# A change to a kernel

A Trainium2 kernel in raw Bass. Each change is traced through the code before it is run; then its result is given, and at the end why.

## The inputs

From the reference program:

~~~python
D_MODEL = 1024
BATCH = 1
SEQ = 256
DEPTH = 2
GRID_W = 64
CTX_LEN = 256
HEAD_DIM = 64
ROPE_THETA = 10000.0
NORM_EPS = 1e-6
NEG_INF = -1e30
A_HEADS = 4
A_KV_HEADS = 2
WINDOW = 128
A_BLOCK = 128
SSD_HEADS = 4
SSD_HEAD_DIM = 64
SSD_GROUPS = 2
SSD_STATE = 64
SSD_CHUNK = 128
SSD_CONV = 4
LRU_WIDTH = 256
LRU_BLOCKS = 4
LRU_BLOCK_DIM = LRU_WIDTH // LRU_BLOCKS
LRU_CONV = 4
LRU_C = 8.0
D_HEADS = 4
D_KV_HEADS = 2
Q_BLOCK = 128
N_EXPERTS = 64
N_EXPERT_GROUPS = 8
TOPK_GROUPS = 4
TOP_K = 8
EXPERT_HIDDEN = 256
SHARED_HIDDEN = 256
ROUTED_SCALE = 2.5
MOE_BLOCK = 128
A_Q = A_HEADS * HEAD_DIM
A_KV = A_KV_HEADS * HEAD_DIM
SSD_INNER = SSD_HEADS * SSD_HEAD_DIM
SSD_BC = SSD_GROUPS * SSD_STATE
SSD_CONV_CH = SSD_INNER + 2 * SSD_BC
D_Q = D_HEADS * HEAD_DIM
D_KV = D_KV_HEADS * HEAD_DIM
IN_SPLITS = (A_Q, A_KV, A_KV,
             SSD_INNER, SSD_INNER, SSD_BC, SSD_BC, SSD_HEADS, SSD_HEADS,
             LRU_WIDTH, LRU_WIDTH,
             D_Q, D_KV, D_KV)
~~~

The reference program's inputs, by name, type and shape:

~~~text
x: float32 [1, 256, 1024]
c: float32 [1, 1024]
ctx: float32 [1, 256, 1024]
c_ctx: float32 [1024]
w_ada: float32 [2, 1024, 6144]
b_ada: float32 [2, 6144]
g_mix_pre: float32 [2, 1024]
g_mix_post: float32 [2, 1024]
g_ffn_pre: float32 [2, 1024]
g_ffn_post: float32 [2, 1024]
w_in: float32 [2, 1024, 2312]
w_out: float32 [2, 1024, 1024]
a_sink: float32 [2, 4]
ssd_conv_w: float32 [2, 4, 512]
ssd_conv_b: float32 [2, 512]
ssd_dt_bias: float32 [2, 2, 4]
ssd_a_log: float32 [2, 2, 4]
ssd_d: float32 [2, 4]
ssd_norm: float32 [2, 256]
lru_conv_w: float32 [2, 4, 256]
lru_conv_b: float32 [2, 256]
lru_w_a: float32 [2, 2, 4, 64, 64]
lru_b_a: float32 [2, 2, 256]
lru_w_i: float32 [2, 2, 4, 64, 64]
lru_b_i: float32 [2, 2, 256]
lru_lambda: float32 [2, 2, 256]
d_q_norm: float32 [2, 64]
d_k_norm: float32 [2, 64]
router_w: float32 [2, 1024, 64]
router_bias: float32 [2, 64]
exp_w_gate: float32 [2, 64, 1024, 256]
exp_w_up: float32 [2, 64, 1024, 256]
exp_w_down: float32 [2, 64, 256, 1024]
sh_w_gate: float32 [2, 1024, 256]
sh_w_up: float32 [2, 1024, 256]
sh_w_down: float32 [2, 256, 1024]
~~~

## The kernel

This version passes the check below. Parts that the changes do not touch are left out, as marked.

~~~python
from contextlib import ExitStack
import concourse.bass as bass
from concourse import mybir
F32 = mybir.dt.float32
BF16 = mybir.dt.bfloat16
I32 = mybir.dt.int32
U32 = mybir.dt.uint32
ALU = mybir.AluOpType
ACT = mybir.ActivationFunctionType
AX = mybir.AxisListType.X
P = 128
DM = 1024
SEQ = 256
CTX = 256
T = CTX + SEQ
NT = T // P
# ... lines 17 to 19 left out
NE = 64
TOPK = 8
HID = 256
SLOTS = 64
# ... lines 24 to 28 left out
LRU_C = 8.0
C_A, C_Z, C_XBC, C_DT, C_LRU, C_D = 0, 512, 768, 1280, 1288, 1800
# ... lines 31 to 37 stand in the diff
for _n, _w in CONST:
    COFF[_n] = _o
    _o += _w
CKEEP = COFF["triS"]
def build(nc, I, out):
    ctx = ExitStack()
    with ctx:
        arena = ctx.enter_context(nc.sbuf_tensor("arena", [P, 53200], F32))
# ... lines 46 to 51 left out
        def at(off, *shape):
            n = 1
            for s in shape:
                n *= s
            v = arena[:, off:off + n]
            if len(shape) == 1:
                return v
            names = "abcd"[:len(shape)]
            return v.rearrange("p (" + " ".join(names) + ") -> p " + " ".join(names),
                               **{k: s for k, s in zip(names[1:], shape[1:])})
        def at16(off, *shape):
            n = 1
            for s in shape:
                n *= s
            v = arena[:, off:off + (n + 1) // 2].bitcast(BF16)
            if len(shape) == 1:
                return v
            names = "abcd"[:len(shape)]
            return v.rearrange("p (" + " ".join(names) + ") -> p " + " ".join(names),
                               **{k: s for k, s in zip(names[1:], shape[1:])})
# ... lines 72 to 76 left out
        rPROJ = region(9284)
        rXC = region(2048)
        rXT = region(1536)
        rC = region(CKEEP)
# ... lines 81 to 83 left out
        rMisc = region(300)
        X = at(rX, NT, DM)
        H = at(rH, NT, DM)
# ... lines 87 to 89 left out
        ring = [rRING + 6144 * k for k in range(3)]
# ... lines 91 to 117 left out
        PTB = [at(rPROJ + 5152 + 1536 + 512 * k, 512) for k in range(2)]
        JUNK = at(rXC, DM)
        OTMP = [at(rXC + 1024 + 512 * k, 512) for k in range(2)]
        IDENT = at(rC + COFF["ident"], P)
        TRIU = at(rC + COFF["triU"], P)
        TRIL = at(rC + COFF["triL"], P)
        IOTA = at(rC + COFF["iota"], P)
# ... lines 125 to 130 stand in the diff
        SSDN = at(o, 256); o += 256
        GQK = at(o, 6, HD); o += 384
        RW = at(o, 8, NE); o += 512
        RB = at(o, NE); o += 64
# ... lines 135 to 162 left out
        MX = at(o + 236, 3, 4)
        CT2 = CT
# ... lines 165 to 170 stand in the diff
        SEL = at(o, NT, NE); o += 256
        TOP = at(o, NT, NG, 8); o += 256
        MR = at(o, NT, NE); o += 256
        CI = at(o, NT, NE); o += 256
        GG = at(o, NT, NE); o += 256
        KV = at16(o, NT, NE, 3); o += 384
# ... lines 177 to 181 left out
        CNT = at(o, NE); o += 64
        NB = at(o, NE); o += 64
        PEND = at(o, NE); o += 64
        PST = at(o, NE); o += 64
        LE = at(o, NE); o += 64
# ... lines 187 to 213 stand in the diff
        SGT = at(rMOD + 1536, T)
        assert o <= rXT + 1536
        KV_DVE = 4
        DG = at(rHT, NT, TOPK - KV_DVE, P)
        YK = [at(rRING + 8192 * k, TOPK, DM) for k in range(2)]
# ... lines 219 to 225 stand in the diff
            s = ctx.enter_context(nc.semaphore(name))
            sems.append(s)
            return s
        sp_land = [sem(f"sp_land{k}") for k in range(3)]
# ... lines 230 to 246 left out
        pool_hr = sem("pool_hr")
        pool_g = [sem("pool_g0"), sem("pool_g1")]
        pool_s = [sem("pool_s0"), sem("pool_s1")]
        pool_go = sem("pool_go")
# ... lines 251 to 273 left out
        pe_rk = sem("pe_rk")
        pe_row = sem("pe_row")
# ... lines 276 to 282 stand in the diff
        pe_pv = sem("pe_pv")
        a_ss = sem("a_ss")
# ... lines 285 to 303 left out
        a_pt = sem("a_pt")
        a_so = sem("a_so")
# ... lines 306 to 312 stand in the diff
        a_fs = sem("a_fs")
        v_q = sem("v_q")
        v_ada = sem("v_ada")
        v_m64 = sem("v_m64")
# ... lines 317 to 322 stand in the diff
        v_u = sem("v_u")
        v_ld = sem("v_ld")
# ... lines 325 to 343 left out
        v_sel = sem("v_sel")
        v_eb = sem("v_eb")
# ... lines 346 to 351 stand in the diff
        v_yk = sem("v_yk")
        v_dg = sem("v_dg")
# ... lines 354 to 373 left out
        with nc.Block() as block:
            @block.sync
            def _(sp):
                for t in range(2):
                    sp.dma_start(X[:, t, :], I["ctx"][0, t * P:(t + 1) * P, :]).then_inc(sp_land[0], 16)
                    sp.dma_start(X[:, 2 + t, :], I["x"][0, t * P:(t + 1) * P, :]).then_inc(sp_land[0], 16)
                sp.dma_start(at(rC, CKEEP), I["consts"][:, 0:CKEEP]).then_inc(sp_land[1], 16)
                sp.dma_start(CRAW, I["consts"][:, CKEEP:CW].rearrange("p (a b) -> p a b", a=3)).then_inc(sp_land[1], 16)
                sp.dma_start(HC[:, 0, :], I["c_ctx"].rearrange("(p c) -> p c", c=8)).then_inc(sp_land[2], 16)
                sp.dma_start(HC[:, 1, :], I["c"][0].rearrange("(p c) -> p c", c=8)).then_inc(sp_land[2], 16)
                sp.wait_ge(sp_land[0], 64)
            @block.scalar
            def _(act):
                act.wait_ge(sp_land[2], 32)
                act.activation(SILC, HC.rearrange("p s c -> p c s"), ACT.Silu).then_inc(a_z, 1)
                act.wait_ge(a_z, 1)
            @block.vector
            def _(dve):
                dve.wait_ge(sp_land[1], 32)
                dve.tensor_copy(IDB, IDENT).then_inc(v_q, 1)
# ... lines 394 to 411 left out
        for l in range(DEPTH):
          last = l == DEPTH - 1
          TS = (2, 3) if last else (0, 1, 2, 3)
          NTS = len(TS)
          T0 = TS[0]
# ... lines 417 to 424 left out
          with nc.Block() as block:
            @block.sync
            def _(sp):
# ... lines 428 to 430 left out
                for n in range(N_STATIC):
# ... lines 432 to 434 left out
                    if n < P_PROJ:
                        sp.dma_start(at(ring[k], 8, 512), w_ada[:, :, n * 512:(n + 1) * 512]).then_inc(sp_land[k], 16)
                    elif n == P_PROJ:
                        sp.dma_start(at(ring[k], 8, 264)[:, :, 0:256], w_in[:, :, C_Z:C_Z + 256]).then_inc(sp_land[k], 16)
                        sp.dma_start(at(ring[k], 8, 264)[:, :, 256:264], w_in[:, :, C_DT:C_DT + 8]).then_inc(sp_land[k], 16)
                    elif n < P_ADA2:
                        c0 = (C_LRU, C_XBC, C_A, C_D)[n - P_PROJ - 1]
                        sp.dma_start(at(ring[k], 8, 512), w_in[:, :, c0:c0 + 512]).then_inc(sp_land[k], 16)
                    elif n < P_OUT:
                        w, c0 = ada2_width[n - P_ADA2], 2 * DM + 768 * (n - P_ADA2)
                        sp.dma_start(at(ring[k], 8, w), w_ada[:, :, c0:c0 + w]).then_inc(sp_land[k], 16)
                    elif n < P_SH:
                        sp.dma_start(at(ring[k], 8, 512), w_out[:, :, (n - P_OUT) * 512:(n - P_OUT + 1) * 512]).then_inc(sp_land[k], 16)
                    else:
                        w = at(ring[k], 2, 8, HID)
                        sp.dma_start(w[:, 0], lay("sh_w_gate", l).rearrange("(p c) n -> p c n", c=8)).then_inc(sp_land[k], 16)
                        sp.dma_start(w[:, 1], lay("sh_w_up", l).rearrange("(p c) n -> p c n", c=8)).then_inc(sp_land[k], 16)
                        sp.dma_start(at(ring[k] + 4096, 2, DM), lay("sh_w_down", l).rearrange("(c p) n -> p c n", c=2)).then_inc(sp_land[k], 16)
                eg = I["exp_w_gate"].rearrange("l e k n -> (l e) k n")
# ... lines 454 to 467 stand in the diff
                    sp.sem_inc(sp_go, 1)
                    sp.wait_ge(pe_gu, used + 1)
                    sp.sem_inc(sp_go, 1)
                    load_up(i * 3 + (3 + u), u)
                    sp.wait_ge(pe_dn, used + 1)
                    sp.sem_inc(sp_go, 1)
# ... lines 474 to 483 left out
                for k in range(3):
                    sp.wait_ge(sp_land[k], base_land[k] + 48 * ((NE - 1 - k) // 3 + 1))
                pairs = sp.value_load(NPR[0:1, 0:1], min_val=1, max_val=MAXB // 2 + 1)
                for u in range(2):
                    sp.wait_ge(pool_s[u], pairs * 16 + 16)
                sp.wait_ge(pe_dn, pairs * 2 + 1)
                sp.sem_inc(sp_go, 1)
                sp.wait_ge(pe_gu, pairs * 2 + 2)
# ... lines 492 to 497 left out
            def _(pool):
# ... lines 499 to 505 left out
                if last:
                    pool.memset(QKV["D"][:, 0:T0, 0:256], 0.0).then_inc(pool_dq, 1)
# ... lines 508 to 544 left out
                for j in range(4):
                    rows = RAD2[32 * j:32 * j + 2]
                    pool.dma_start(raw[j], rows[:, 0:960].rearrange("s (n w) -> s n w", n=5)).then_inc(pool_raw, 16)
                    pool.dma_start(raw_end[j], rows[:, 960:1024]).then_inc(pool_raw, 16)
# ... lines 549 to 555 left out
                pool.wait_ge(v_yn, NTS)
# ... lines 557 to 559 left out
                pool.wait_ge(v_x, NTS)
                pool.dma_start(MOD[:, 2, S0:], row_bcast(fin[3][S0:])).then_inc(pool_gate2, 16)
# ... lines 562 to 590 stand in the diff
                        pool.indirect_dma_start(out=yrows, out_offset=bass.IndirectOffsetOnAxis(ap=SIXS[u], axis=0),
# ... lines 592 to 599 stand in the diff
                pool.dma_reset(all_sems)
            @block.scalar
            def _(act):
                EPSC = COLS[:, 4:5]
                def out_of_transposes(base, tiles):
                    for j in range(2 * len(tiles)):
                        act.wait_ge(pe_tr, base + j + 1)
                        t, hh = tiles[j // 2], j % 2
                        act.activation(HT[:, 4 * hh:4 * hh + 4, tile_of(t)],
                                       bank[j % 2 if base else 6 + j % 2][:, :].rearrange("p (c n) -> p c n", c=4), ACT.Copy).then_inc(a_tr, 1)
                for t in range(NT):
                    act.activation(H[:, t, :], X[:, t, :], ACT.Square, accum_out=SS[:, t:t + 1]).then_inc(a_ss, 1)
                act.wait_ge(a_ss, 4)
                act.activation(SSTD, SS, ACT.Sqrt, bias=EPSC, scale=1.0 / DM).then_inc(a_ss, 1)
                r = 0
                for name, rows, pat in (("lru_conv_w", 8, "j (k p) -> (j k) p"), ("lru_conv_b", 2, "(k p) -> k p"),
# ... lines 616 to 619 left out
                    act.dma_start(PR[r:r + rows, :], lay(name, l).rearrange(pat, p=P)[0:rows]).then_inc(act_pr, 16)
# ... lines 621 to 629 left out
                for d in range(2):
                    for gi, name in enumerate(("lru_w_a", "lru_w_i")):
                        src = lay(name, l)[d].rearrange("(k two) i j -> two i k j", two=2)
                        for half in range(2):
                            dst = BD[64 * half:64 * half + 64, 4 * d + 2 * gi:4 * d + 2 * gi + 2, 64 * half:64 * half + 64]
                            act.dma_start(dst, src[half]).then_inc(act_par, 16)
                            n += 1
                for dst, src in ((DTB, lay("ssd_dt_bias", l).rearrange("d h -> (d h)")),
# ... lines 638 to 640 left out
                    act.dma_start(dst, row_bcast(src)).then_inc(act_par, 16)
# ... lines 642 to 734 left out
                for j in range(6):
                    act.wait_ge(pe_qk, j + 1)
                    q0 = 0 if j % 3 == 2 else K0
                    act.activation(QT["AD"[j // 3]][:, j % 3, q0:], bank[4 + j % 4][:, q0:], ACT.Copy).then_inc(a_qk, 1)
                for u in range(NU + 2):
# ... lines 740 to 750 left out
                    if u >= 2:
# ... lines 752 to 756 left out
                        act.activation(PTB[w % 2][:, 0:nk], bank[2 + w % 2][:, 0:nk], ACT.Copy).then_inc(a_pt, 1)
                for i, t in enumerate(TS):
# ... lines 759 to 764 left out
                    act.activation(SSTD[:, t:t + 1], SSO[:, t:t + 1], ACT.Sqrt, bias=EPSC, scale=1.0 / DM).then_inc(a_so, 1)
                    act.wait_ge(v_x, i + 1)
                    act.activation(H[:, t, :], X[:, t, :], ACT.Square, accum_out=SS[:, t:t + 1]).then_inc(a_ss, 1)
                    act.wait_ge(a_ss, 6 + 2 * i)
                    act.activation(SSTD[:, t:t + 1], SS[:, t:t + 1], ACT.Sqrt, bias=EPSC, scale=1.0 / DM).then_inc(a_ss, 1)
                out_of_transposes(8, TS)
                act.wait_ge(pe_rt, 1)
                act.activation(SGT[0:64, K0:], bank[0][0:64, K0:], ACT.Sigmoid).then_inc(a_rt, 1)
                for k in range(2):
                    act.wait_ge(pe_sh, 2 * k + 1)
# ... lines 775 to 804 stand in the diff
                for i, t in enumerate(TS):
# ... lines 806 to 808 left out
                    act.activation(H[:, 0, :], YS[:, t, :], ACT.Square, accum_out=SS[:, t:t + 1]).then_inc(a_fs, 1)
                act.wait_ge(a_fs, NTS)
                act.activation(SSTD[:, T0:], SS[:, T0:], ACT.Sqrt, bias=EPSC, scale=1.0 / DM).then_inc(a_fs, 1)
            @block.tensor
            def _(pe):
                def transposes(base, tiles):
                    for j in range(2 * len(tiles)):
                        t, hh = tiles[j // 2], j % 2
                        pe.wait_ge(v_h, base // 2 + j // 2 + 1)
                        if base + j >= 2:
                            pe.wait_ge(a_tr, base + j - 1)
                        for q in range(4):
                            c = 4 * hh + q
                            src = H[:, t, c:DM:8] if base else H[:, t, c * P:(c + 1) * P]
# ... lines 823 to 843 left out
                pe.transpose(bank[5][:, 0:66], PR[0:66, :], IDENT[0:66, 0:66]).then_inc(pe_pc, 1)
# ... lines 845 to 1015 left out
                def shared_down(j):
                    t, hf = TS[j // 2], j % 2
                    if j >= 2:
                        pe.wait_ge(a_sd, j - 1)
                    for k in range(2):
                        ins = pe.matmul(bank[2 + hf][:, :], SHT[:, k, tile_of(t)], wd[:, k, hf * 512:(hf + 1) * 512], start=(k == 0), stop=(k == 1))
                    ins.then_inc(pe_sd, 1)
# ... lines 1023 to 1041 left out
                pe.transpose(bank[0][0:1, 0:P], EB[:, 0:1], IDENT).then_inc(pe_row, 1)
                pe.sem_inc(pe_gu, 1)
                pe.sem_inc(pe_dn, 1)
                for j in range(NTS - 1, NTS + 1):
                    shared_down(j)
                pe.wait_ge(v_tab, 1)
# ... lines 1048 to 1074 stand in the diff
                    pe.wait_ge(sp_land[k], e * 16 + (base_land[k] + 48 - 16 * k))
                def down(b_par, k):
                    wv = at(ring[k] + 4096, 2, DM)
                    for c in range(2):
                        for cg in range(2):
                            ins = pe.matmul(bank[2 + b_par][64 * cg:64 * cg + 64, :], HIDT[b_par][:, c, :], wv[:, c, cg * 512:(cg + 1) * 512],
# ... lines 1081 to 1098 stand in the diff
                        up(0, k, range(8), True)
# ... lines 1100 to 1110 stand in the diff
                            pe.wait_ge(v_hid, b + 1)
                            up(1 - u, k, range(5, 6), False)
# ... lines 1113 to 1116 left out
                        with pe.Else():
                            with pe.If(slot == 1):
# ... lines 1119 to 1125 stand in the diff
                        pe.wait_ge(a_y, b + 1)
                        with pe.If(slot_now == 0):
# ... lines 1128 to 1134 left out
                pe.wait_ge(v_hid, pairs * 2 + 1)
                pe.sem_inc(pe_go, 1)
                pe.wait_ge(a_y, pairs * 2 + 2)
                pe.sem_inc(pe_go, 1)
# ... lines 1139 to 1148 left out
            def _(dve):
# ... lines 1150 to 1156 left out
                for t in range(NT):
                    dve.tensor_scalar(H[:, t, :], X[:, t, :], RSTD[:, t:t + 1], None, ALU.mult).then_inc(v_h, 1)
# ... lines 1159 to 1285 left out
                for i, t in enumerate(TS):
# ... lines 1287 to 1300 left out
                    ds = slice(dirs[0], dirs[-1] + 1)
# ... lines 1302 to 1365 left out
                for i, t in enumerate(TS):
# ... lines 1367 to 1371 left out
                    for hf in range(2):
# ... lines 1373 to 1375 left out
                        ins = dve.tensor_tensor(X[:, t, c], X[:, t, c], OTMP[hf], ALU.add)
                    ins.then_inc(v_x, 1)
                    dve.wait_ge(a_ss, 7 + 2 * i)
                    link(dve.reciprocal(RSTD[:, t:t + 1], SSTD[:, t:t + 1]))
                    dve.wait_ge(pool_mod2, 32)
# ... lines 1381 to 1386 stand in the diff
                dve.memset(BASE, 0.0).then_inc(v_pcl, 1)
                dve.memset(TAB, NE - 1).then_inc(v_pcl, 1)
                dve.wait_ge(v_pcl, 6)
                link(dve.tensor_scalar(KV[:, :, :, 0], KV[:, :, :, 0], COLS[:, 0:1], None, ALU.add))
                for t in range(NT):
                    link(dve.memset(KV[:, t, :, 1], float(P * t)))
                dve.wait_ge(pe_rtt, 1)
                sc, bi, sel, gr, ci, gg = (v[:, T0:] for v in (SC, BI, SEL, GR, CI, GG))
                dve.tensor_copy(sc, bank[1][:, 64 * T0:256].rearrange("p (t e) -> p t e", t=NTS)).then_inc(v_sc, 1)
# ... lines 1396 to 1419 left out
                dve.tensor_copy(SELB[:, T0:], sel).then_inc(v_sel, 1)
# ... lines 1421 to 1439 left out
                dve.tensor_scalar(EB[:, 0:1], EB[:, 1:2], float(NE - 1), None, ALU.min).then_inc(v_eb, 1)
# ... lines 1441 to 1445 left out
                link(dve.tensor_scalar(NBH[0:1, :], PEND[0:1, NE - 1:NE], 0.5, 0.25, ALU.mult, ALU.add))
                link(dve.tensor_copy(NPR, NBH[0:1, :]))
                dve.wait_ge(pe_row, 1)
                dve.tensor_copy(TAB[0:1, 0:P], bank[0][0:1, 0:P]).then_inc(v_tab, 1)
# ... lines 1450 to 1481 stand in the diff
                link(dve.tensor_scalar(wsum, wsum, ROUTED_SCALE, None, ALU.mult))
                link(dve.tensor_tensor(sc, sc, wsum.unsqueeze(2).broadcast_to([P, NTS, NE]), ALU.mult))
                for t in TS:
                    for k in range(TOPK):
                        link(dve.scalar_tensor_tensor(out=LE, in0=CI[:, t, :], scalar=float(k + 1), in1=SC[:, t, :],
                                                      op0=ALU.is_equal, op1=ALU.mult, accum_out=WK[:, t, k:k + 1]))
                for t in TS:
# ... lines 1489 to 1518 stand in the diff
                        dve.wait_ge(a_sd, 2 * NTS)
# ... lines 1520 to 1528 left out
                dve.wait_ge(a_fs, NTS + 1)
                link(dve.reciprocal(RSTD[:, T0:], SSTD[:, T0:]))
                dve.wait_ge(pool_gate2, 16)
                for t in TS:
                    link(dve.scalar_tensor_tensor(out=YS[:, t, :], in0=YS[:, t, :], scalar=RSTD[:, t:t + 1], in1=MOD[:, 2, t // 2, :],
                                                  op0=ALU.mult, op1=ALU.mult))
                    dve.tensor_tensor(X[:, t, :], X[:, t, :], YS[:, t, :], ALU.add).then_inc(v_end, 1)
                dve.wait_ge(v_end, NTS)
          nc.all_engine_barrier(sems_to_clear=all_sems)
        with nc.Block() as block:
            @block.sync
            def _(sp):
                for t in range(2):
                    sp.dma_start(out[0, t * P:(t + 1) * P, :], X[:, 2 + t, :]).then_inc(sp_land[0], 16)
                sp.wait_ge(sp_land[0], 32)
def host_constants():
    import numpy as np
    p = np.arange(P)[:, None]
    f = np.arange(P)[None, :]
    c = np.zeros((P, CW), np.float32)
    def put(name, v):
        c[:, COFF[name]:COFF[name] + v.shape[1]] = v
# ... lines 1551 to 1557 stand in the diff
    pos = np.arange(SEQ)
    inv = np.float32(10000.0) ** (-np.arange(0, HD // 2, 2, dtype=np.float32) / np.float32(HD // 2))
    ang = np.concatenate([(pos // 64).astype(np.float32)[:, None] * inv, (pos % 64).astype(np.float32)[:, None] * inv], axis=-1)
    for name, v in (("cos", np.cos(ang)), ("sin", np.sin(ang))):
        put(name, v.astype(np.float32).reshape(2, P, 32).transpose(1, 0, 2).reshape(P, 64))
    cols = np.zeros((P, 16), np.float32)
    pp = np.arange(P)
    cols[:, 0] = pp + 1
    cols[:, 1] = pp
# ... lines 1567 to 1572 stand in the diff
PARAMS = 16 * (8 + 6 + 6 + 1)
# ... lines 1574 to 1590 left out
~~~

## The check

Each version is built for the chip and then run in the instruction-level simulator with its race detector on. The run must end, and the outputs must be finite and agree with the reference within bounds. A version can fail by a data race, a semaphore race, a deadlock, NaN or inf, wrong values, a read of memory that it has not written, or a refusal by the build. The simulator fills memory that was never written with NaN and refuses most reads of bytes that still belong to an earlier tile.

## Change 1, to the kernel above

~~~diff
--- before.py
+++ after.py
@@ -31,7 +31,7 @@
 MAXB = (T * TOPK + NE * (SLOTS - 1)) // SLOTS
 TABN = 144
 CONST = [("ident", 128), ("triU", 128), ("triL", 128), ("iota", 128), ("cos", 64), ("sin", 64),
-         ("cols", 16), ("triS", 128), ("negL", 128), ("negU", 128)]
+         ("cols", 16), ("dup4", 128), ("dup2", 128), ("triS", 128), ("negL", 128), ("negU", 128)]
 CW = sum(w for _, w in CONST)
 COFF = {}
 _o = 0
@@ -125,6 +125,8 @@
         COS = at(rC + COFF["cos"], 2, 32)
         SIN = at(rC + COFF["sin"], 2, 32)
         COLS = at(rC + COFF["cols"], 16)
+        DUP4 = at(rC + COFF["dup4"], P)
+        DUP2 = at(rC + COFF["dup2"], P)
         CRAW = at(rH, 3, P)
         IDB, NEGL, NEGU, TRISB, ONESB = (at16(rB16 + 64 * k, P) for k in range(5))
         o = rPar
@@ -165,6 +167,7 @@
         HC = at(rMisc + 256, 2, 8)
         SILC = at(rMisc + 272, 8, 2)
         YS = at(rPROJ, NT, DM)
+        HP = at(rPROJ, NT, DM)
         o = rPROJ + 4096
         SC = at(o, NT, NE); o += 256
         BI = at(o, NT, NE); o += 256
@@ -187,27 +190,28 @@
         RROW = at(o, P); o += 128
         WSUM = at(o, NT); o += 4
         EB = at(o, 4); o += 4
-        OH = [at16(o + 256 * k, NT, P) for k in range(2)]; o += 512
+        OH = at16(o, NT, P); o += 256
         XG = [at(o + 512 * k, 512) for k in range(2)]; o += 1024
-        HS = at(o, 256); o += 256
+        HS = at(o, P); o += P
+        HIDB = at(o, P); o += P
         assert o <= rPROJ + 9284, o - rPROJ
-        HIDB = at(rMisc, 256)
         o = rXC
-        XGT = [at(o + 512 * k, 4, 2, SLOTS) for k in range(2)]; o += 1024
+        XGT = [at(o + 512 * k, 8, SLOTS) for k in range(2)]; o += 1024
         YSB = [at(o + 512 * k, 512) for k in range(2)]; o += 1024
         o = rXT
         HIDT = [at(o + 128 * k, 2, SLOTS) for k in range(2)]; o += 256
         SIXT = arena[:, o:o + TABN].bitcast(U32); o += TABN
         SIXS = [arena[:, o + k:o + k + 1].bitcast(U32) for k in range(2)]; o += 2
-        GIX = [arena[:, o + k:o + k + 1].bitcast(U32) for k in range(2)]; o += 2
+        GIX = arena[:, o:o + 4].bitcast(U32); o += 4
         TAB = arena[0:1, o:o + TABN].bitcast(I32); o += TABN
         TABP = arena[0:1, o:o + NE].bitcast(I32); o += NE
         NPR = arena[0:1, o:o + 1].bitcast(I32); o += 1
         NBH = at(o, 1); o += 1
-        RR = at(o, 4); o += 4
+        RR = at(o, NT, 2); o += 8
         BASE = at(o, 1); o += 1
         M3 = at(o, 4); o += 4
         TK = at(o, 4); o += 4
+        VX = at(o, 8); o += 8
         ONES64 = at(o, NE); o += 64
         SHT = at(rMOD, 2, T)
         SHS = at(rMOD + 1024, T)
@@ -219,7 +223,7 @@
         bank = [ctx.enter_context(nc.psum_tensor(f"bank{k}", [P, 512], F32)) for k in range(8)]
         mod_raw = nc.dram_tensor("mod_raw", (2, 4 * DM), F32, kind="Internal").ap()
         mod_fin = nc.dram_tensor("mod_fin", (64, P), F32, kind="Internal").ap()
-        hrows = nc.dram_tensor("hrows", (2 * (T + 1), 512), F32, kind="Internal").ap()
+        hrows = nc.dram_tensor("hrows", (4 * (T + 1), 256), F32, kind="Internal").ap()
         yrows = nc.dram_tensor("yrows", (2 * (TOPK * T + 1), 512), F32, kind="Internal").ap()
         sems = []
         def sem(name):
@@ -276,7 +280,7 @@
         pe_meta = sem("pe_meta")
         pe_gu = sem("pe_gu")
         pe_dn = sem("pe_dn")
-        pe_x = sem("pe_x")
+        pe_sp = sem("pe_sp")
         pe_h = sem("pe_h")
         pe_go = sem("pe_go")
         pe_yk = sem("pe_yk")
@@ -306,7 +310,6 @@
         a_rt = sem("a_rt")
         a_sh = sem("a_sh")
         a_sd = sem("a_sd")
-        a_xe = sem("a_xe")
         a_si = sem("a_si")
         a_h = sem("a_h")
         a_y = sem("a_y")
@@ -317,6 +320,7 @@
         v_pc = sem("v_pc")
         v_pcl = sem("v_pcl")
         v_h = sem("v_h")
+        v_hp = sem("v_hp")
         v_hm = sem("v_hm")
         v_v36 = sem("v_v36")
         v_c8 = sem("v_c8")
@@ -346,6 +350,8 @@
         v_tab = sem("v_tab")
         v_oh = sem("v_oh")
         v_ix = sem("v_ix")
+        v_vx = sem("v_vx")
+        v_xt = sem("v_xt")
         v_hid = sem("v_hid")
         v_six = sem("v_six")
         v_ml = sem("v_ml")
@@ -454,14 +460,13 @@
                 eu = I["exp_w_up"].rearrange("l e k n -> (l e) k n")
                 ed = I["exp_w_down"].rearrange("l e k n -> (l e) k n")
                 def load_up(e, k):
-                    w = at(ring[k], 2, 2, 4, HID)
+                    w = at(ring[k], 2, 8 * HID)
                     for j, src in enumerate((eg, eu)):
-                        sp.dma_start(w[:, j].rearrange("p h c n -> p h (c n)"),
-                                     src[bass.ds(l * NE + e, 1)].rearrange("a (h p c) n -> p (a h) (c n)", h=2, c=4)
+                        sp.dma_start(w[:, j], src[bass.ds(l * NE + e, 1)].rearrange("a (p c) n -> p (a c n)", c=8)
                                      ).then_inc(sp_land[k], 16)
                 def load_down(e, k):
-                    sp.dma_start(at(ring[k] + 4096, 2 * DM),
-                                 ed[bass.ds(l * NE + e, 1)].rearrange("a (p c) n -> p (a c n)", c=2)).then_inc(sp_land[k], 16)
+                    sp.dma_start(at(ring[k] + 4096, 2, DM),
+                                 ed[bass.ds(l * NE + e, 1)].rearrange("a (c p) n -> p (a c) n", c=2)).then_inc(sp_land[k], 16)
                 def reload(i, u):
                     used = sp.value_load(TABP[0:1, bass.ds(i * 3 + u, 1)], min_val=0, max_val=MAXB)
                     sp.wait_ge(sp_land[u], i * 48 + (base_land[u] + 48))
@@ -562,29 +567,33 @@
                 for k in range(2):
                     pool.memset(XG[k], 0.0).then_inc(pool_clr, 1)
                 pool.wait_ge(pool_clr, 9)
-                hdst = hrows[2:2 * (T + 1), :].rearrange("(t p h) n -> t p (h n)", t=NT, h=2)
+                hdst = hrows[4:4 * (T + 1), :].rearrange("(t p h) n -> t p (h n)", t=NT, h=4)
                 for i, t in enumerate(TS):
-                    pool.wait_ge(v_h, NT + i + 1)
-                    pool.dma_start(hdst[t], H[:, t, :]).then_inc(pool_hr, 16)
+                    pool.wait_ge(v_hp, i + 1)
+                    pool.dma_start(hdst[t], HP[:, t, :]).then_inc(pool_hr, 16)
                 pool.wait_ge(pool_hr, 16 * NTS)
                 for k in range(2):
-                    pool.dma_start(hrows[k:k + 1, :], X[0:1, 0, 0:512]).then_inc(pool_s[k], 16)
+                    pool.dma_start(hrows[k:k + 1, :], X[0:1, 0, 0:256]).then_inc(pool_s[k], 16)
                 def gather(k):
-                    pool.indirect_dma_start(out=XG[k], out_offset=None, in_=hrows,
-                                            in_offset=bass.IndirectOffsetOnAxis(ap=GIX[k], axis=0),
-                                            bounds_check=2 * (T + 1) - 1, oob_is_err=False).then_inc(pool_g[k], 16)
-                for b in range(3):
-                    pool.wait_ge(v_ix, b + 1)
-                    if b >= 2:
-                        pool.wait_ge(pe_x, b - 1)
-                    gather(b % 2)
+                    for h in range(2):
+                        pool.indirect_dma_start(out=XG[k][:, 256 * h:256 * h + 256], out_offset=None, in_=hrows,
+                                                in_offset=bass.IndirectOffsetOnAxis(ap=GIX[:, 2 * k + h:2 * k + h + 1], axis=0),
+                                                bounds_check=4 * (T + 1) - 1, oob_is_err=False).then_inc(pool_g[k], 16)
+                for j in range(2):
+                    pool.wait_ge(v_ix, j + 1)
+                    for k in range(2):
+                        if j:
+                            pool.wait_ge(v_xt, k + 1)
+                        gather(k)
                 pairs = pool.value_load(NPR[0:1, 0:1], min_val=1, max_val=MAXB // 2 + 1)
                 with pool.Fori(0, pairs) as i:
                     for u in range(2):
-                        pool.wait_ge(v_ix, i * 2 + (u + 4))
-                        pool.wait_ge(pe_x, i * 2 + (u + 2))
+                        if u == 0:
+                            pool.wait_ge(v_ix, i + 3)
+                            pool.sem_inc(pool_go, 1)
+                        pool.wait_ge(v_xt, i * 2 + (u + 3))
                         pool.sem_inc(pool_go, 1)
-                        gather((u + 1) % 2)
+                        gather(u)
                         pool.wait_ge(v_six, i * 2 + (u + 1))
                         pool.wait_ge(a_y, i * 2 + (u + 3))
                         pool.sem_inc(pool_go, 1)
@@ -592,8 +601,8 @@
                                                 in_=YSB[u], in_offset=None,
                                                 bounds_check=2 * (TOPK * T + 1) - 1, oob_is_err=False
                                                 ).then_inc(pool_s[u], 16)
-                pool.wait_ge(pool_g[0], pairs * 16 + 32)
-                pool.wait_ge(pool_g[1], pairs * 16 + 16)
+                for u in range(2):
+                    pool.wait_ge(pool_g[u], pairs * 32 + 64)
                 for u in range(2):
                     pool.wait_ge(pool_s[u], pairs * 16 + 16)
                 pool.sem_inc(pool_go, 1)
@@ -775,30 +784,25 @@
                     if k:
                         act.wait_ge(v_shm, k)
                     act.activation(SHS[:, K0:], bank[2 + 2 * k][:, K0:], ACT.Silu).then_inc(a_sh, 1)
+                act.wait_ge(pool_hr, 16 * NTS)
                 for j in range(2 * NTS):
                     act.wait_ge(pe_sd, j + 1)
                     act.activation(YS[:, TS[j // 2], (j % 2) * 512:(j % 2 + 1) * 512], bank[2 + j % 2][:, :], ACT.Copy).then_inc(a_sd, 1)
                 act.sem_inc(a_y, 2)
-                def xe(b_par, val):
-                    act.wait_ge(pe_x, val)
-                    act.activation(XGT[b_par], bank[(4, 6)[b_par]][:, :].rearrange("p (c h s) -> p c h s", c=4, h=2), ACT.Copy).then_inc(a_xe, 1)
                 def silu(b_par, val, free):
                     act.wait_ge(pe_gu, val + 1)
                     if free is not None:
                         act.wait_ge(v_hid, free)
-                    act.activation(HS[64:128, :], bank[b_par][0:64, 0:HID], ACT.Silu).then_inc(a_si, 1)
+                    act.activation(HS, bank[b_par][:, 0:P], ACT.Silu).then_inc(a_si, 1)
                 act.wait_ge(v_tab, 1)
                 pairs = act.value_load(NPR[0:1, 0:1], min_val=1, max_val=MAXB // 2 + 1)
-                xe(0, 1)
-                xe(1, 2)
                 silu(0, 1, None)
                 act.preload_act_table(ACT.Silu)
                 with act.Fori(0, pairs) as i:
                     for u in range(2):
                         act.wait_ge(pe_h, i * 2 + (u + 1))
-                        act.activation(HIDT[u], bank[5][:, 0:2 * SLOTS].rearrange("p (c s) -> p c s", c=2), ACT.Copy).then_inc(a_h, 1)
+                        act.activation(HIDT[u], bank[5][:, 0:P].rearrange("p (c s) -> p c s", c=2), ACT.Copy).then_inc(a_h, 1)
                         silu(1 - u, i * 2 + (u + 2), i * 2 + (u + 1))
-                        xe(u, i * 2 + (u + 3))
                         act.wait_ge(pe_dn, i * 2 + (u + 2))
                         act.wait_ge(pool_s[u], i * 16 + 16)
                         act.activation(YSB[u], bank[2 + u][:, :], ACT.Copy).then_inc(a_y, 1)
@@ -1048,27 +1052,29 @@
                 pairs = pe.value_load(NPR[0:1, 0:1], min_val=1, max_val=MAXB // 2 + 1)
                 def expert_of(b):
                     return pe.value_load(TAB[0:1, bass.ds(b, 1)], min_val=0, max_val=NE - 1)
-                def meta(b_par, b, val_oh, val_ix):
-                    e = expert_of(b)
+                def meta(b, val_oh, val_vx):
+                    es = [expert_of(b + k) for k in range(2)]
                     pe.wait_ge(v_oh, val_oh)
+                    if val_vx is not None:
+                        pe.wait_ge(v_vx, val_vx)
+                    for t in TS:
+                        for k in range(2):
+                            ins = pe.matmul(bank[7][64 * k:64 * k + 64, 0:3], OH[:, t, 64 * k:64 * k + 64],
+                                            KV[:, t, bass.ds(es[k], 1), :].rearrange("p a c -> p (a c)"),
+                                            start=(t == T0), stop=(t == NT - 1))
+                    ins.then_inc(pe_meta, 1)
+                def spread(val_vx, val_ix):
+                    pe.wait_ge(v_vx, val_vx)
                     if val_ix is not None:
                         pe.wait_ge(v_ix, val_ix)
-                    for t in TS:
-                        ins = pe.matmul(bank[7][:, 0:3], OH[b_par][:, t, :], KV[:, t, bass.ds(e, 1), :].rearrange("p a c -> p (a c)"),
-                                        start=(t == T0), stop=(t == NT - 1))
-                    ins.then_inc(pe_meta, 1)
-                def turn_tokens(b_par, val):
-                    pe.wait_ge(pool_g[b_par], val)
-                    for c in range(4):
-                        ins = pe.transpose(bank[(4, 6)[b_par]][:, c * P:(c + 1) * P], XG[b_par][:, c:512:4], IDENT)
-                    ins.then_inc(pe_x, 1)
+                    pe.matmul(bank[7][:, 8:12], DUP4, VX[:, 0:4], start=True, stop=True)
+                    pe.matmul(bank[7][:, 12:14], DUP2, VX[:, 4:6], start=True, stop=True).then_inc(pe_sp, 1)
                 def up(b_par, k, chunks, last):
-                    wv = at(ring[k], 2, 2, 4, HID)
-                    for c8 in chunks:
-                        hh, c = c8 // 4, c8 % 4
-                        for gu in range(2):
-                            ins = pe.matmul(bank[b_par][64 * gu:64 * gu + 64, 0:HID], XGT[b_par][:, c, hh, :], wv[:, gu, hh, c, :],
-                                            start=(c8 == 0), stop=(c8 == 7))
+                    wv = at(ring[k], 2, 8, HID)
+                    for c in chunks:
+                        for nh in range(2):
+                            ins = pe.matmul(bank[b_par][64 * nh:64 * nh + 64, 0:HID].rearrange("p (g n) -> p g n", g=2), XGT[b_par][:, c, :],
+                                            wv[:, :, c, P * nh:P * nh + P], start=(c == 0), stop=(c == 7))
                     if last:
                         ins.then_inc(pe_gu, 1)
                 def expert_landed(e, k):
@@ -1081,18 +1087,15 @@
                                             start=(c == 0), stop=(c == 1))
                     ins.then_inc(pe_dn, 1)
                 def turn_hidden():
-                    for c in range(2):
-                        ins = pe.transpose(bank[5][:, c * SLOTS:(c + 1) * SLOTS], HIDB[64:128, c:HID:2], IDENT[64:128, 64:128])
-                    ins.then_inc(pe_h, 1)
-                meta(0, 0, 1, None)
-                meta(1, 1, 2, 1)
-                for j in range(NTS + 1, 2 * NTS):
-                    shared_down(j)
-                turn_tokens(0, 16)
-                meta(0, 2, 3, 2)
-                turn_tokens(1, 16)
+                    pe.transpose(bank[5][:, 0:P], HIDB, IDENT).then_inc(pe_h, 1)
+                for j in range(3):
+                    meta(2 * j, j + 1, j if j else None)
+                    spread(j + 1, j if j else None)
+                    if j == 0:
+                        for q in range(NTS + 1, 2 * NTS):
+                            shared_down(q)
                 e = expert_of(0)
-                pe.wait_ge(a_xe, 1)
+                pe.wait_ge(v_xt, 1)
                 for k in range(3):
                     with pe.If(e % 3 == k):
                         expert_landed(e, k)
@@ -1100,11 +1103,14 @@
                 with pe.Fori(0, pairs) as i:
                     for u in range(2):
                         b = i * 2 + u
-                        meta(1 - u, b + 3, b + 4, b + 3)
+                        if u == 0:
+                            meta(b + 6, i + 4, i + 3)
+                        else:
+                            spread(i + 4, i + 3)
                         slot_now = None if u == 0 else slot
                         e = expert_of(b + 1)
                         slot = pe.snap(e % 3)
-                        pe.wait_ge(a_xe, b + 2)
+                        pe.wait_ge(v_xt, b + 2)
                         def up_and_turn(k):
                             expert_landed(e, k)
                             up(1 - u, k, range(0, 5), False)
@@ -1119,7 +1125,6 @@
                                 up_and_turn(1)
                             with pe.Else():
                                 up_and_turn(2)
-                        turn_tokens(u, i * 16 + 32)
                         if u == 0:
                             slot_now = pe.snap(expert_of(b) % 3)
                         pe.wait_ge(a_h, b + 1)
@@ -1381,6 +1386,9 @@
                     link(dve.scalar_tensor_tensor(out=H[:, t, :], in0=X[:, t, :], scalar=RSTD[:, t:t + 1], in1=MOD[:, 0, t // 2, :],
                                                   op0=ALU.mult, op1=ALU.mult))
                     dve.tensor_tensor(H[:, t, :], H[:, t, :], MOD[:, 1, t // 2, :], ALU.add).then_inc(v_h, 1)
+                    dve.wait_ge(v_h, NT + i + 1)
+                    dve.tensor_copy(HP[:, t, :].rearrange("p (q c d) -> p q d c", q=4, c=8),
+                                    H[:, t, :].rearrange("p (q d c) -> p q d c", q=4, c=8)).then_inc(v_hp, 1)
                 dve.memset(GS12, 1.0e30).then_inc(v_pcl, 1)
                 dve.memset(ONES64, 1.0).then_inc(v_pcl, 1)
                 dve.memset(KV[:, :, :, 0], 0.0).then_inc(v_pcl, 1)
@@ -1450,32 +1458,73 @@
                 dve.wait_ge(v_tab, 1)
                 def expert_of(b):
                     return dve.value_load(TAB[0:1, bass.ds(b, 1)], min_val=0, max_val=NE - 1)
-                def one_hot(par, b, chain):
-                    e = expert_of(b)
-                    if not (isinstance(b, int) and b == 0):
-                        dve.wait_ge(v_oh, b)
-                    chain(dve.tensor_scalar(RR[:, T0:].unsqueeze(2), GG[:, T0:, bass.ds(e, 1)], BASE[:, 0:1], None, ALU.subtract))
-                    chain(dve.tensor_scalar(BASE, BASE, float(SLOTS), None, ALU.add))
-                    dve.tensor_tensor(OH[par][:, T0:], IOTA.unsqueeze(1).broadcast_to([P, NTS, P]),
-                                      RR[:, T0:].unsqueeze(2).broadcast_to([P, NTS, P]), ALU.is_equal).then_inc(v_oh, 1)
-                def rows(par, b, six, chain):
-                    if not (isinstance(b, int) and b == 0):
-                        dve.wait_ge(v_ix, b)
+                def one_hot(b, val, chain):
+                    es = [expert_of(b + k) for k in range(2)]
+                    if val is not None:
+                        dve.wait_ge(pe_meta, val)
+                    for k in range(2):
+                        chain(dve.tensor_scalar(RR[:, T0:, k:k + 1], GG[:, T0:, bass.ds(es[k], 1)], BASE[:, 0:1], None, ALU.subtract))
+                    chain(dve.tensor_scalar(BASE, BASE, float(P), None, ALU.add))
+                    return dve.tensor_tensor(OH[:, T0:].rearrange("p t (k s) -> p t k s", k=2),
+                                             IOTA.rearrange("p (k s) -> p k s", k=2).unsqueeze(1).broadcast_to([P, NTS, 2, SLOTS]),
+                                             RR[:, T0:].unsqueeze(3).broadcast_to([P, NTS, 2, SLOTS]), ALU.is_equal).then_inc(v_oh, 1)
+                def slots(val, val_sp, chain):
+                    dve.wait_ge(pe_meta, val)
+                    if val_sp is not None:
+                        dve.wait_ge(pe_sp, val_sp)
                     chain(dve.tensor_copy(M3[:, 0:3], bank[7][:, 0:3]))
                     chain(dve.tensor_scalar(TK[:, 0:1], M3[:, 0:1], 0.0, BIG_ROW, ALU.is_equal, ALU.mult))
                     chain(dve.scalar_tensor_tensor(out=TK[:, 1:2], in0=M3[:, 0:1], scalar=M3[:, 1:2], in1=TK[:, 0:1], op0=ALU.add, op1=ALU.add))
-                    chain(dve.tensor_scalar(GIX[par], TK[:, 1:2], 2.0, COLS[:, 2:3], ALU.mult, ALU.add))
                     chain(dve.tensor_tensor(TK[:, 2:3], TK[:, 1:2], M3[:, 2:3], ALU.add))
-                    dve.tensor_scalar(six, TK[:, 2:3], 2.0, COLS[:, 2:3], ALU.mult, ALU.add).then_inc(v_ix, 1)
-                one_hot(0, 0, link)
-                one_hot(1, 1, link)
-                for b in range(3):
-                    dve.wait_ge(pe_meta, b + 1)
-                    if b == 2:
-                        dve.wait_ge(pool_g[0], 16)
-                    rows(b % 2, b, SIXT[:, b:b + 1], link)
-                    if b < 2:
-                        one_hot(b % 2, b + 2, link)
+                    chain(dve.tensor_scalar(VX[:, 0:4], COLS[:, 10:14], TK[:, 1:2], None, ALU.mult))
+                    dve.tensor_scalar(VX[:, 4:6], COLS[:, 14:16], TK[:, 2:3], None, ALU.mult).then_inc(v_vx, 1)
+                def indices(six, val, chain):
+                    dve.wait_ge(pe_sp, val)
+                    chain(dve.tensor_scalar(six, bank[7][:, 12:14], COLS[:, 2:3], None, ALU.add))
+                    dve.tensor_scalar(GIX, bank[7][:, 8:12], COLS[:, 5:6], None, ALU.add).then_inc(v_ix, 1)
+                def turn_tokens(k, val):
+                    dve.wait_ge(pool_g[k], val)
+                    dve.transpose(XGT[k].rearrange("p c (h s) -> p h c s", h=2),
+                                  XG[k].rearrange("p (h c d) -> p h c d", h=2, c=8)).then_inc(v_xt, 1)
+                one_hot(0, None, link)
+                slots(1, None, link)
+                one_hot(2, 1, link)
+                indices(SIXT[:, 0:2], 1, link)
+                slots(2, 1, link)
+                one_hot(4, 2, link)
+                for k in range(2):
+                    turn_tokens(k, 32)
+                indices(SIXT[:, 2:4], 2, link)
+                slots(3, 2, link)
+                one_hot(6, 3, link)
+                def product(par, val, hfree):
+                    dve.wait_ge(a_si, val)
+                    if hfree is not None:
+                        dve.wait_ge(pe_h, hfree)
+                    dve.tensor_tensor(HIDB, HS, bank[par][:, P:2 * P], ALU.mult).then_inc(v_hid, 1)
+                product(0, 1, None)
+                pairs = dve.value_load(NPR[0:1, 0:1], min_val=1, max_val=MAXB // 2 + 1)
+                PER = 9
+                with dve.Fori(0, pairs) as i:
+                    n = [0]
+                    def chain(ins):
+                        n[0] += 1
+                        ins.then_inc(v_ml, 1)
+                        dve.wait_ge(v_ml, i * PER + n[0])
+                    for u in range(2):
+                        b = i * 2 + u
+                        dve.wait_ge(pe_gu, b + 2)
+                        turn_tokens(u, i * 32 + 64)
+                        product(1 - u, b + 2, b + 1)
+                        if u == 0:
+                            dve.wait_ge(pool_g[1], i * 32 + 64)
+                            indices(SIXT[:, bass.ds(i * 2 + 4, 2)], i + 3, chain)
+                            slots(i + 4, i + 3, chain)
+                        else:
+                            one_hot(b + 7, i + 4, chain)
+                        dve.wait_ge(pool_s[u], i * 16 + 16)
+                        dve.tensor_copy(SIXS[u], SIXT[:, bass.ds(b, 1)]).then_inc(v_six, 1)
+                    assert n[0] == PER, n[0]
                 wsum = WSUM[:, T0:]
                 link(dve.tensor_reduce(wsum, sc, AX, ALU.add))
                 link(dve.reciprocal(wsum, wsum))
@@ -1489,30 +1538,6 @@
                     for k in range(KV_DVE, TOPK):
                         ins = dve.tensor_scalar(DG[:, t, k - KV_DVE, :], IDENT, WK[:, t, k:k + 1], None, ALU.mult)
                 ins.then_inc(v_dg, 1)
-                def product(par, val, hfree):
-                    dve.wait_ge(a_si, val)
-                    if hfree is not None:
-                        dve.wait_ge(pe_h, hfree)
-                    dve.tensor_tensor(HIDB[64:128, :], HS[64:128, :], bank[par][64:128, 0:HID], ALU.mult).then_inc(v_hid, 1)
-                product(0, 1, None)
-                pairs = dve.value_load(NPR[0:1, 0:1], min_val=1, max_val=MAXB // 2 + 1)
-                PER = 7
-                with dve.Fori(0, pairs) as i:
-                    for u in range(2):
-                        b = i * 2 + u
-                        n = [0]
-                        def chain(ins):
-                            n[0] += 1
-                            ins.then_inc(v_ml, 1)
-                            dve.wait_ge(v_ml, b * PER + n[0])
-                        dve.wait_ge(pe_meta, b + 4)
-                        dve.wait_ge(pool_g[1 - u], i * 16 + 16 * (1 + u))
-                        rows(1 - u, b + 3, SIXT[:, bass.ds(b + 3, 1)], chain)
-                        one_hot(u, b + 4, chain)
-                        product(1 - u, b + 2, b + 1)
-                        dve.wait_ge(pool_s[u], i * 16 + 16)
-                        dve.tensor_copy(SIXS[u], SIXT[:, bass.ds(b, 1)]).then_inc(v_six, 1)
-                        assert n[0] == PER, n[0]
                 for i, t in enumerate(TS):
                     dve.wait_ge(sp_yk[i % 2], 16 * (i // 2 + 1))
                     if i == 0:
@@ -1551,7 +1576,9 @@
     put("ident", (p == f).astype(np.float32))
     put("triU", (p <= f).astype(np.float32))
     put("triL", (p >= f).astype(np.float32))
-    put("iota", np.broadcast_to(f % SLOTS, (P, P)).astype(np.float32))
+    put("iota", np.broadcast_to(f, (P, P)).astype(np.float32))
+    put("dup4", (p % 32 == f % 32).astype(np.float32))
+    put("dup2", (p % 64 == f % 64).astype(np.float32))
     put("triS", (p < f).astype(np.float32))
     put("negL", np.where(p > f, np.float32(NEG), np.float32(0)))
     put("negU", np.where(f > p, np.float32(NEG), np.float32(0)))
@@ -1567,6 +1594,11 @@
     cols[:, 2] = pp >= 64
     cols[:, 3] = 1.0
     cols[:, 4] = EPS
+    cols[:, 5] = pp // 32
+    for k in range(4):
+        cols[:, 10 + k] = 4.0 * (pp // 32 == k)
+    for k in range(2):
+        cols[:, 14 + k] = 2.0 * (pp // 64 == k)
     cols[:, 9] = (pp % 32) // 8 == 2
     put("cols", cols)
     return c
~~~

### Trace

1. Hunks in order.
- CONST gains `dup4` and `dup2`; DUP4 and DUP2 are their views.
- HP is added over `rPROJ`, aliasing YS.
- OH becomes a single buffer, HS and HIDB become [P,128], XGT becomes [8, SLOTS], GIX has 4 columns, RR is [NT,2], VX is new.
- hrows becomes 4(T+1) rows of 256. pe_x and a_xe go; pe_sp, v_hp, v_vx and v_xt arrive.
- SP: layouts of load_up and load_down.
- Pool: two gathers per block, new counts.
- Act: xe removed, silu on 128 partitions, a wait on pool_hr.
- PE: meta handles a pair, spread is new, turn_tokens is gone, `up` and turn_hidden are reshaped.
- DVE: HP copy, one_hot, slots, indices, turn_tokens; expert loop moved ahead of the WK/DG work.
- Host: iota, dup4, dup2, cols 5 and 10 to 15.

2. Space. RPROJ loses 256 words at OH; HS plus HIDB take 256, as HS did. In rXT, 256+144+2+4+144+64+1+1+8+1+4+4+8+64 = 705, under 1536. CKEEP grows by 256 words (1 KiB); the full arena sum is left out.

3. Does HP give the right rows? `"p (q c d) -> p q d c"` from `"p (q d c) -> p q d c"` puts H[256q+8d+c] at HP[256q+32c+d]. Row 4*token+q of hrows holds quarter q, starting at row 4 for token 1. The copy waits `v_h, NT + i + 1`, the DMA waits `v_hp, i + 1`, and Act waits `pool_hr, 16 * NTS` before writing YS over HP. That alias closes. The earlier tenants of these words lie partly in omitted lines.

4. Index arithmetic. VX[p,n] is 4*TK1 where p//32 == n. `DUP4` yields out[m,n] = 4*TK1[32n + m%32]; adding COLS 5 gives + m//32. With n = 2k+h this is block k, slot 32h+m%32, quarter m//32. Each output has one nonzero term. DUP2 yields 2*TK2[64n + m%64] plus (m>=64), which fits the 64*cg rows of `down`. BIG_ROW's value is left out; multiplying it by zero is harmless if it is finite.

5. DVE transpose. Block 32j: XGT[32j+d, c, 32h+s] = XG[32j+s, h, c, d] = H[256j+8d+c] = H[8(32j+d)+c]. Weights now use `(p c)`, row 8p+c. They agree. The Trainium skill gives DVE 32x32 blocks, which is what this needs.

6. `up`: rows 64nh+s; columns 0:128 gate, 128:256 up, both for hidden 128nh+n. The two nh groups lie in different quadrants, so their starts do not clear each other. HIDB[64nh+s,n] transposes to bank 5 [n,64nh+s], so HIDT has hidden 128c+n, and `(c p)` in load_down agrees. DMA counts per slot stay 2+1, so the 48 remains right.

7. one_hot: BASE advances by 128 per pair, IOTA is 0..127, and GG-BASE equals 64k+s for block k. Prologue makes pairs 0,1,2,3 (v_oh 4); the loop at i makes pair i+4 from experts 2i+8, 2i+9. At i=63 that is 134,135, inside TABN=144. SIXT reaches 131.

8. Gather counts. Each gather(k) adds 32. Prologue brings both to 64; turn_tokens waits 32, then 64 at i=0, 96 at i=1. Pool at (i,u) waits `v_xt` 2i+u+3, raised by DVE's turn in the same (i,u). GIX is rewritten in loop i only after pool_g[0] and pool_g[1] reach 32i+64, so the gathers reading it are done. Final wait pairs*32+64 matches.

9. Deadlock check at i=0. DVE u=0 needs pe_gu 2 (initial 1 plus block 0), turns block 2, needs a_si 2 and pe_h 1 from PE's block-1 pass, then pe_sp 3 from the prologue, then pe_meta 4 from PE `meta(b + 6, ...)`. PE u=1 spread needs v_vx 4 and v_ix 3, both raised in DVE u=0. At u=1, turning block 3 needs pe_gu 3. At i=1, pool_g[1] 96 needs Pool past scatter u=0, hence a_y 3, after PE down(0). A middle trip shifts `pe_gu`, `a_si`, `pe_h` and `a_y` by 2, `pe_sp`, `pe_meta`, `v_vx` and `v_ix` by 1, and `pool_g[1]` by 32. On the last trip the extra blocks are gathered as on every trip and the tail waits count them. PER: indices 1 + slots 5 + one_hot 3 = 9. No cycle is printed.

10. Buffer reuse. VX is rewritten after `pe_sp`; OH after `pe_meta`; HIDB after `pe_h`; XGT after `pe_gu, b + 2`. Each has its wait. SIXT columns 0:2 are chained before the SIXS copy.

11. Bank 7 carries both the meta result, `bank[7][64 * k:64 * k + 64, 0:3]`, and the spread result, `bank[7][:, 8:12]` and `12:14`. DVE reads the latter in `indices`. What orders the next meta against that read? PE prologue: meta(0), spread(1), shared_down, then `meta(2, 2, 1)`, which waits v_oh 2 and v_vx 1. DVE: slots(1) raises v_vx to 1, one_hot(2) raises v_oh to 2, and only then does `indices(SIXT[:, 0:2], 1, link)` start. Both meta waits are already met. The read waits only pe_sp 1, an earlier PE instruction. The shared_down calls wait on a_sd, not on DVE. So PE writes columns 0:3 while DVE may read 8:14, on all four quadrants of one bank.

12. Do later trips close it? Pair 2's meta waits v_oh 3 and v_vx 2; `indices(SIXT[:, 2:4], 2, link)` comes after one_hot(4) and the turns, so it is unordered too. In loop i, meta waits v_oh i+4 and v_vx i+3, both from before that trip, while indices(i+3) runs in the same trip. The v_ix wait sits only in spread. The old meta waited on v_ix, whose increment followed the sole read of bank 7, and no other DVE read of it remained open.

13. Do the disjoint columns excuse it? By bytes nothing overlaps: 0:3 is guarded by v_vx, 8:14 by v_ix. The Trainium skill's PSUM page says a TensorE write and a VectorE read on one bank and quadrant collide even at disjoint columns, and asks for guards by bank and quadrant. The start flags are harmless by comparison: clearing bits leaves data, and the meta groups are closed before spread starts.

14. Moved WK/DG work: it reads sc, CI and WSUM, none touched by the loop. Where PE waits on v_dg is left out.

15. Weighing. Arithmetic, counts and buffer reuse close. The one fault found is the unordered PE write and DVE read of bank 7, present in the prologue and on every loop trip. A check of bank conflicts meets it at the second meta; a check of bytes alone would let it through, which is the remaining doubt. The forecast is a PSUM bank conflict.

Verdict before the run: it fails with a data race (chance of passing: 40 in 100).

### Result

The version was refused by the build.

~~~text
AssertionError: matmul with a register-addressed operand needs every operand at partition 0; out starts at partition 64
  line 1620, in kernel: build(nc, aps, out)
  line 816, in build: @block.tensor
  line 1092, in _: meta(2 * j, j + 1, j if j else None)
  line 1062, in meta: ins = pe.matmul(bank[7][64 * k:64 * k + 64, 0:3], OH[:, t, 64 * k:64 * k + 64],
~~~

## Trying a fix

The build refuses a matmul whose operand is addressed by a register unless every operand starts at partition 0. In `meta`, `bass.ds(es[k], 1)` takes KV's column from a loaded expert number, and change 1 writes `bank[7][64 * k:64 * k + 64, 0:3]`: for k = 1 the out starts at 64. The 64-row outputs of `up` and `down` use fixed addresses, so they do not share the slip. A repair that keeps the register index has to keep both experts of a pair while starting each out at partition 0. The full 128-column OH can go against each expert into its own three columns, 0:3 and 3:6; `slots` then takes rows 0:64 and 64:128 from them. The k loop must be outermost, or the second group's start clears the first group's bits while it is open. One more chained copy makes PER 10.

~~~diff
--- before.py
+++ after.py
@@ -1058,7 +1058,7 @@
                     if val_vx is not None:
                         pe.wait_ge(v_vx, val_vx)
-                    for t in TS:
-                        for k in range(2):
-                            ins = pe.matmul(bank[7][64 * k:64 * k + 64, 0:3], OH[:, t, 64 * k:64 * k + 64],
+                    for k in range(2):
+                        for t in TS:
+                            ins = pe.matmul(bank[7][:, 3 * k:3 * k + 3], OH[:, t, :],
                                             KV[:, t, bass.ds(es[k], 1), :].rearrange("p a c -> p (a c)"),
                                             start=(t == T0), stop=(t == NT - 1))
@@ -1473,5 +1473,6 @@
                     if val_sp is not None:
                         dve.wait_ge(pe_sp, val_sp)
-                    chain(dve.tensor_copy(M3[:, 0:3], bank[7][:, 0:3]))
+                    for k in range(2):
+                        chain(dve.tensor_copy(M3[64 * k:64 * k + 64, 0:3], bank[7][64 * k:64 * k + 64, 3 * k:3 * k + 3]))
                     chain(dve.tensor_scalar(TK[:, 0:1], M3[:, 0:1], 0.0, BIG_ROW, ALU.is_equal, ALU.mult))
                     chain(dve.scalar_tensor_tensor(out=TK[:, 1:2], in0=M3[:, 0:1], scalar=M3[:, 1:2], in1=TK[:, 0:1], op0=ALU.add, op1=ALU.add))
@@ -1505,5 +1506,5 @@
                 product(0, 1, None)
                 pairs = dve.value_load(NPR[0:1, 0:1], min_val=1, max_val=MAXB // 2 + 1)
-                PER = 9
+                PER = 10
                 with dve.Fori(0, pairs) as i:
                     n = [0]
~~~

Every operand of the register-addressed matmul now starts at partition 0, and columns 0:6 stay clear of the spread results in 8:14. Both copies precede v_vx, on which the next meta waits. The chained count is 1 + 6 + 3 = 10. The unused halves hold finite sums that nothing reads. The remaining risk is a fault the refusal hid: the bank 7 overlap of PE writes and DVE reads from steps 11 and 12, or a refusal of the four-dimensional DVE transpose. Chance of passing: 62 in 100.

The patched version failed with a data race.

~~~text
PsumBankConflict: PSUM bank conflict (core 0): PE WRITE(bank7) and the earlier DVE READ(bank7) both use PSUM bank 7, partitions 0-31, and nothing orders them: the earlier instruction is DVE instruction #521 and engine PE is only synchronized with DVE instructions through #519. Two engines may not access one 2048-byte PSUM bank within the same 32-partition quadrant at the same time, reads included and whether or not their bytes overlap (here partitions 0-127 on DVE and 0-127 on PE): the bank is one single-ported RAM per partition and the hardware does not arbitrate. On trn2 the NEFF runs to completion and NRT reports TRAINIUM_NC_ERROR_TYPE_PSUM_COLLISION (NRT_EXEC_COMPLETED_WITH_ERR, code 1004), a colliding read can return corrupted data and a colliding Activation or DVE write is mostly dropped; measured for every pairing of a PE write, an Activation read or write and a DVE read or write in one block, clean across quadrants and across banks. Order the two with a semaphore wait, or put them on different banks. (neuron-cc's scheduler fences such pairs, in a pass concourse does not run; 
~~~

### A second try, on top of the first

The first fault is gone: the build completes, and the overlap of steps 11 and 12, which the refusal hid, now shows. DVE #521 fits the GIX read of `bank[7][:, 8:12]` in the first `indices`; PE is synchronized only through #519, which fits the v_oh 2 increment of `one_hot(2)`. The second meta waits for v_oh 2 and v_vx 1, both raised before that read, and writes bank 7. In the loop, meta waits for v_vx i + 3 while the same trip still reads. Meta must also wait for v_ix at that same count. In the loop that alone would deadlock: `indices` stands behind `product`, which needs a_si from PE's `up` after meta. So `indices`, with its pool_g[1] wait, moves ahead of `product`; `slots` stays behind it.

~~~diff
--- before.py
+++ after.py
@@ -1058,4 +1058,5 @@
                     if val_vx is not None:
                         pe.wait_ge(v_vx, val_vx)
+                        pe.wait_ge(v_ix, val_vx)
                     for k in range(2):
                         for t in TS:
@@ -1517,8 +1518,9 @@
                         dve.wait_ge(pe_gu, b + 2)
                         turn_tokens(u, i * 32 + 64)
-                        product(1 - u, b + 2, b + 1)
                         if u == 0:
                             dve.wait_ge(pool_g[1], i * 32 + 64)
                             indices(SIXT[:, bass.ds(i * 2 + 4, 2)], i + 3, chain)
+                        product(1 - u, b + 2, b + 1)
+                        if u == 0:
                             slots(i + 4, i + 3, chain)
                         else:
~~~

Bank 7 now alternates: meta, `slots` read, spread, `indices` read, next meta, each behind a wait. The moved `indices` needs pe_sp i + 3 and both gathers at 32i + 64, which come from the prologue or the trip before, so PE's new wait cannot close a cycle. The chained count stays 10. Remaining risk lies in faults that this one hid: the four-dimensional DVE transpose, bank use in left-out lines, or another ordering or value fault of the large change. Chance of passing: 76 in 100.

The patched version passed the check.

The run confirms both cures together for the check; the loop reordering was not tested alone, and the patched version was not run on a chip. "while the same trip still reads" is no hazard: that read follows meta through `pe_gu` and `a_si`. The patch over-orders: `v_ix` waits in the two later prologue metas suffice. In the loop it gives up the freedom of `meta` to run ahead of that trip's `indices`.

## Why change 1 failed

The rule that decides the refusal comes from the message: a register-addressed operand in a matmul needs every operand at partition 0. Before the change `KV` was register-addressed too, but beside the output `bank[7][:, 0:3]`.

The second fault falls under the PSUM rule of bank and quadrant, which holds at disjoint columns as well. There the old `meta` was protected by its wait on `v_ix`, raised after the bank 7 read.

On a chip. The build refuses this version, so no program exists and nothing reaches a chip.

The trace in hindsight. No step tested the operands of `meta`. Step 6 looked at outputs from partition 64 only in `up`, and steps 11 to 13 took the `meta` matmuls as legal and studied only their order. The printed code shows the combination: `bass.ds(es[k], 1)` with `es` from `pe.value_load`, beside an output slice from `64 * k`. The changed start partition was the thing to question. The rule itself is known from the message.

The second fault, in steps 11 and 13, holds on the printed code in the prologue, as does the prologue part of step 12; the first try's run reported it. Step 12 is false for the loop, and so is "on every loop trip" in step 15. In trip i, `indices` follows `product(1 - u, b + 2, b + 1)`, whose wait on `a_si` needs the `pe_gu` that PE raises after that trip's `meta`. The `meta` of the next trip waits for the `v_vx` that `slots` raises after `indices`. The patched version orders the prologue with the `v_ix` wait. Step 15 ranked this ordering fault first without a check of the build, which stops before any race can be seen.

To carry over. When a matmul takes any operand through a register index, check that every operand, the PSUM output included, starts at partition 0, before studying its order against other engines.
